# A change to a kernel

A Trainium2 kernel in raw Bass. Each change is traced through the code before it is run; then its result is given, and at the end why.

## The inputs

From the reference program:

~~~python
D_MODEL = 2048
BATCH = 1
SEQ = 128
DEPTH = 1
DEC_BATCH = 1
DEC_SEQ = 512
PAST_LEN = 128
GRID_W = 64
HEAD_DIM = 128
N_DIFF_HEADS = 8
DIFF_QK_DIM = HEAD_DIM // 2
N_GQA_HEADS = 8
N_GQA_KV_HEADS = 2
GQA_GROUP = N_GQA_HEADS // N_GQA_KV_HEADS
MIX_WIDTH = (N_DIFF_HEADS + N_GQA_HEADS) * HEAD_DIM
DIFF_QK_W = N_DIFF_HEADS * 2 * DIFF_QK_DIM
DIFF_V_W = N_DIFF_HEADS * HEAD_DIM
GQA_Q_W = N_GQA_HEADS * HEAD_DIM
GQA_KV_W = N_GQA_KV_HEADS * HEAD_DIM
IN_PROJ_W = 2 * DIFF_QK_W + DIFF_V_W + GQA_Q_W + 2 * GQA_KV_W
N_EXPERTS = 16
CAPACITY_FACTOR = 2
D_EXPERT = D_MODEL // 2
Q_BLOCK = 128
ROPE_THETA = 10000.0
NORM_EPS = 1e-6
N_MOD = 6
kernel_name = "hybrid_diff_gqa_ec_diffusion_step"
~~~

The reference program's inputs, by name, type and shape:

~~~text
x_prompt: float32 [1, 128, 2048]
x_sample: float32 [1, 512, 2048]
c: float32 [1, 2048]
cache_diff_k: float32 [1, 1, 128, 8, 2, 64]
cache_diff_v: float32 [1, 1, 128, 8, 128]
cache_gqa_k: float32 [1, 1, 128, 2, 128]
cache_gqa_v: float32 [1, 1, 128, 2, 128]
c_ctx: float32 [2048]
norm1_g: float32 [1, 2048]
norm2_g: float32 [1, 2048]
w_mod: float32 [1, 2048, 12288]
b_mod: float32 [1, 12288]
w_in: float32 [1, 2048, 4608]
w_out: float32 [1, 2048, 2048]
diff_lambda_q1: float32 [1, 64]
diff_lambda_k1: float32 [1, 64]
diff_lambda_q2: float32 [1, 64]
diff_lambda_k2: float32 [1, 64]
diff_subln_g: float32 [1, 128]
gqa_q_norm_g: float32 [1, 128]
gqa_k_norm_g: float32 [1, 128]
w_router: float32 [1, 2048, 16]
w_expert_gate: float32 [1, 16, 2048, 1024]
w_expert_up: float32 [1, 16, 2048, 1024]
w_expert_down: float32 [1, 16, 1024, 2048]
final_norm_g: float32 [2048]
~~~

## The kernel

This version passes the check below. Parts that the changes do not touch are left out, as marked.

~~~python
import math
from contextlib import ExitStack
import numpy as np
import concourse.bass as bass
from concourse import mybir
from concourse.alu_op_type import AluOpType as ALU
F32 = mybir.dt.float32
F32R = mybir.dt.float32r
BF16 = mybir.dt.bfloat16
U32 = mybir.dt.uint32
ACT = mybir.ActivationFunctionType
AX = mybir.AxisListType.X
# ... lines 13 to 15 left out
LAT, CTX = 512, 128
TOK = LAT + CTX
NT = TOK // P
TL = LAT // P
PAST = 128
NB = 512
HD = 128
DH, GH, KVH = 8, 8, 2
HEADS = DH + GH
GRP = GH // KVH
PROJ = 4608
VW = DH * HD + KVH * HD
NE = 16
DE = 1024
CL, CX = 2 * LAT // NE, 2 * CTX // NE
# ... lines 31 to 49 left out
NORM_BLOCKS = [b for b in ORDER if b >= 6]
KEY_BLOCKS = (8, 2, 3)
HALVES = 8 * len(ORDER)
PARTS = [(k, 2) for k in range(0, 16, 2)]
PART_CHUNKS = [2 * size for _, size in PARTS]
PART_AT = [sum(PART_CHUNKS[:i]) for i in range(len(PARTS) + 1)]
GROUPS = [f"A{i}" for i in range(len(PARTS))] + [2, 3, 4]
N_MODA = 2 * KC
assert PART_AT[-1] == N_MODA
N_MAC = 2 * KC
N_PAIRED = N_MODA + N_MAC
MACS_AT = [(), tuple(range(2, 16, 2)), tuple(range(0, 16, 2)), (0, 4, 6, 8, 10, 12, 14, 15),
           (*range(0, 16, 2), 15)] + [()] * 4
N_HALF = 2 * KC
HALVES_AT = [()] * 5 + [tuple(range(1, 16)), tuple(range(16)), (2,), ()]
HALF_FILLS = [len(range(i, N_HALF, 3)) for i in range(3)]
assert sum(map(len, MACS_AT)) == N_MAC and sum(map(len, HALVES_AT)) == N_HALF
LATE_AT = {1: 3, 2: 3, 3: 3, 4: 3, 5: 3, 6: 1, 7: 2, 8: 2, 9: 3, 10: 3, 11: 3, 12: 3,
           13: 3, 14: 3, 15: 2, 16: 2, 17: 3, 18: 3, 19: 3, 20: 3, 21: 3, 22: 3, 23: 2, 24: 2}
RAW_AT = {3: (0,), 4: (1,), 5: (2,), 6: (3, 4)}
FIRST_UNIT_K = 13
ROWS_EVEN = (6, 8, 10, 12, 14)
ROWS_AT = {7: (7, 9, 11, 12, 13), 8: (6, 8, 10, 11, 12)}
ROUTER_AT = {5: (0,), 7: (1, 2)}
LATE_SUM_AT = {7: 0, 13: 1, 19: 2, 26: 3}
assert sum(LATE_AT.values()) == 4 * KC
def make_units():
    diff = [(t, j) for t in range(TL) for j in range(DH)]
    gqa = [(t, DH + j) for t in range(TL) for j in range(DH)]
    diff.insert(10, (TL, 0))
    diff.insert(20, (TL, 4))
    gqa.insert(15, (TL, DH))
    gqa.insert(25, (TL, DH + 4))
    return [x for pair in zip(diff, gqa) for x in pair]
SEQ = make_units()
UNITS = len(SEQ)
AT = {(t, j + i): u for u, (t, j) in enumerate(SEQ) for i in range(4 if t == TL else 1)}
assert len(AT) == NT * HEADS and all((j < DH) == (u % 2 == 0) for (_, j), u in AT.items())
TURNED = [2, 0, 3, 1]
HI_AT = [10, 11, *range(10), *range(12, 16)]
SAME_BEFORE = [sum((j < DH) == (SEQ[u][1] < DH) for _, j in SEQ[:u]) for u in range(UNITS)]
TAILS = [sum(t < TL and j < DH for t, j in SEQ[:u + 1]) for u in range(UNITS)]
NORMED = sorted(((t, r) for t in range(NT) for r in range(2)), key=lambda x: AT[x[0], 4 * x[1] + 3])
def last_of(t, r):
    return AT[t, 4 * r + 3]
def make_turns():
    want = []
    for t in range(NT):
        want += [(last_of(t, r) + (5 if r < 2 else 3), t, r) for r in range(4)]
    at, after = {}, []
    for u, t, r in sorted(want):
        while u in at:
            u += 1
        if u < UNITS:
            at[u] = (t, r)
        else:
            after.append((t, r))
    return at, after
OT_AT, OT_AFTER = make_turns()
OT_LIST = [OT_AT[u] for u in sorted(OT_AT)] + OT_AFTER
assert len(OT_LIST) == 4 * NT and OT_AFTER == [(TL - 1, 3), (TL - 1, 1)]
def group_of(n):
    return max(i for i in range(len(PARTS)) if PART_AT[i] <= n) if n < N_MODA else len(PARTS) + (n - N_MODA) // KC
def place_in_group(n):
    i = group_of(n)
    return (n - PART_AT[i], PART_CHUNKS[i]) if n < N_MODA else (n % KC, KC)
def make_steps():
    def mods(*ns):
        return [("mod", n) for n in ns]
    def first(*ks, tiles=tuple(range(NT))):
        return [("projk", ORDER[0], k, tiles) for k in ks]
    def parts_of_rows(i, *splits):
        k0, size = PARTS[i]
        out = [("cols", i)]
        for j in range(size):
            out.append(("xsplit", k0 + j))
            out += [("split", u) for u in splits[j:j + 1]]
        return out
    def turned(t, *groups):
        return [("x", t, g) for g in groups]
# ... lines 130 to 141 stand in the diff
    for o, b in enumerate(ORDER):
        for k in range(14 if o == 0 else 0, KC):
            steps.append(("projk", b, k, tuple(range(NT))))
            if o == 0 and k in (14, 15):
# ... lines 146 to 152 stand in the diff
            later = [x for x in later if x[0] > 0]
            if k in MACS_AT[o]:
                steps.append(("mac", c))
                c += 1
                if c % KC == 0:
                    mi = group_of(c - 1)
                    later.append((4, ("macsum", mi)))
                    later.append((4, ("modcopy", mi)))
                    if GROUPS[mi] in (3, 4):
                        later.append((6, ("cols", mi)))
            if k in HALVES_AT[o]:
                steps.append(("half", piece))
                piece += 1
                if piece == KC:
                    later.append((3, ("halfsum", 0)))
                if piece == N_HALF:
                    later += [(10, ("halfsum", 1)), (10, ("modcopy", third)), (12, ("cols", third))]
            if o > 0 and ORDER[o - 1] in ROWS_BLOCKS and k in ROWS_AT.get(o, ROWS_EVEN):
                steps.append(("rows", ORDER[o - 1], ROWS_AT.get(o, ROWS_EVEN).index(k)))
            if (o, k) == (len(ORDER) - 1, FIRST_UNIT_K):
                steps.append(("first_unit",))
            if k % 2 == 1:
                u = 8 * o + k // 2
                if k == KC - 1:
                    steps.append(("block_out", b))
                if o == 1 and k == 1:
                    steps += [("split", u + HI_B - 1), ("shape", ORDER[0], 0)]
                if o > 0 and u + HI_B < HALVES:
                    steps.append(("split", u + HI_B))
                if (o, k) == (1, 5):
                    steps.append(("lam",))
                if k == KC - 1 and b in NORM_BLOCKS:
                    steps.append(("squares", b))
                if o > 0 and ORDER[o - 1] in ROWS_BLOCKS and k // 2 < NT and (o, k) != (1, 1):
                    steps.append(("shape", ORDER[o - 1], k // 2))
    assert piece == N_HALF and c == N_PAIRED and not later
    return steps
STEPS = make_steps()
def make_loads():
    order = [("mod", n) for n in range(4)] + [("proj", 0)]
    order += [("mod", n) for n in range(4, 10)] + [("proj", 1)]
    order += [("mod", n) for n in range(10, 18)] + [("proj", 2)]
    order += [("mod", n) for n in range(18, 26)] + [("proj", 3)]
    order += [("mod", n) for n in range(26, N_MODA)]
    return order + [("proj", c) for c in range(4, 4 * len(ORDER))]
LOADS = make_loads()
XP = [s for s in STEPS if s[0] in ("cvec", "vectors", "bmod", "paired", "cache", "x", "rows", "cols")]
def transposes_before(step):
    n = 0
    for s in XP:
        if s == step:
            return n
        n += 1
XP_TOTAL = len(XP)
def taken_by_act(step):
    if step[0] == "x":
        return step[2] == 3 or step[1] >= 2 and step[2] == 2
    return step[0] in ("rows", "cache")
XP_ACT = [taken_by_act(s) for s in XP]
XP_TAKES = [sum(a == XP_ACT[i] for a in XP_ACT[:i + 1]) for i in range(XP_TOTAL)]
XP_PAIRED = [i for i, s in enumerate(XP) if s[0] != "x"]
ROPED = [(b, t) for b in ROWS_BLOCKS for t in range(NT) if b >= 6 or t < TL]
def proj_count(b, t):
    return ORDER.index(b) * NT + t + 1
def build(nc, a, laid, outs):
    (x_prompt, x_sample, cvec, cache_dk, cache_dv, cache_gk, cache_gv, c_ctx, norm1_g, norm2_g, w_mod, b_mod,
     lq1, lk1, lq2, lk2, subln_g, qn_g, kn_g, w_router, final_g) = a
    y_prompt, y_sample, new_dk, new_dv, new_gk, new_gv = outs
    rope, w_mod_q, w_in_b, w_out_b, w_expert = laid
    ctx = ExitStack()
    with ctx:
        def sb(name, shape, dt=F32):
            return ctx.enter_context(nc.sbuf_tensor(name, shape, dt))
        def sem(name):
            return ctx.enter_context(nc.semaphore(name))
        acc_d = nc.dram_tensor("acc_d", [TOK, D], F32, kind="Internal").ap()
        x1_d = nc.dram_tensor("x1_d", [TOK, D + ROW_PAD], F32, kind="Internal").ap()
        gv_d = nc.dram_tensor("gv_d", [TOK, KVH * HD], F32, kind="Internal").ap()
        dv_d = nc.dram_tensor("dv_d", [TOK, NB], F32, kind="Internal").ap()
        mod_d = nc.dram_tensor("mod_d", [2, 2, D], F32, kind="Internal").ap()
        H0 = 0
        L0 = H0 + KC * TOK
        Q0 = L0 + KC * TOK
        K0 = Q0 + HEADS * TOK
        R0 = K0 + (DH + KVH) * (TOK + PAST)
        W0 = R0 + RING_B * SLOT
        B0 = W0 + HI_B * HALF
        END = B0 + 6016
        M0 = Q0 + DH * TOK
        def rounded_views(stage, runs):
            views, at_word = {}, 0
            with ExitStack() as laid:
                for name, offset, count, words in sorted(runs, key=lambda r: r[1]):
                    if offset > at_word:
                        laid.enter_context(nc.sbuf_tensor(f"{stage}_below_{name}", [P, offset - at_word], F32R))
                    views[name] = [laid.enter_context(nc.sbuf_tensor(f"{stage}_{name}{i}", [P, words], F32R))
                                   for i in range(count)]
                    at_word = offset + count * words
            return views
        OUT_AT = [R0, R0 + SLOT, K0 + HI_D * HALF, K0 + HI_D * HALF + SLOT]
        E_LAST = W0 + 7040
        UNIT_AT = [R0 + NB, L0 + SLOT, L0 + 3 * SLOT, K0, K0 + 2 * SLOT, L0 - SLOT]
        E_AT = [u + SLOT * i for u in UNIT_AT for i in range(2)]
        assert len(E_AT) == RING_E and E_LAST + SLOT == END and K0 + 4 * SLOT == R0 + NB and R0 + NB + 2 * SLOT == W0 + NB
        parts_B = rounded_views("B", [("x_hi", H0, KC, TOK), ("x_lo", L0, KC, TOK), ("w_lo", R0, RING_B, SLOT),
                                      ("w_hi", W0, HI_B, HALF)])
        parts_D = rounded_views("D", [("oT_hi", H0, HEADS, TOK), ("oT_lo", L0, HEADS, TOK), ("w_hi", K0, HI_D, HALF),
                                      ("w_lo2", OUT_AT[2], 1, SLOT), ("w_lo3", OUT_AT[3], 1, SLOT),
                                      ("w_lo0", OUT_AT[0], 1, SLOT), ("w_lo1", OUT_AT[1], 1, SLOT)])
        arena = sb("arena", [P, END])
        def at(off, *dims):
            v = arena[:, off:off + int(np.prod(dims))]
            if len(dims) == 2:
                v = v.rearrange("p (a b) -> p a b", a=dims[0])
            elif len(dims) == 3:
                v = v.rearrange("p (a b c) -> p a b c", a=dims[0], b=dims[1])
            elif len(dims) == 4:
                v = v.rearrange("p (a b c d) -> p a b c d", a=dims[0], b=dims[1], c=dims[2])
            return v
        xrows = at(Q0, NT, D)
        xT = at(L0, KC, TOK)
        junkA = at(W0, D)
        vrows = at(H0 + RING_A * SLOT, P)[0:32, :]
        brows = at(H0 + RING_A * SLOT + 128, P)[0:96, :]
        lamv = at(K0 + (DH + KVH - 1) * (TOK + PAST), 2, 2, DQ)
        prows = at(H0 + RING_A * SLOT + 256, 2 * P)[0:24, :]
        cdk_rows = at(Q0 + 2 * D, DH * HD)
        cgk_rows = at(K0 + DH * (TOK + PAST), KVH * HD)
        grows = at(H0 + RING_A * SLOT + 1792, P)[0:33, :]
        x_full = at(B0 + 4096, TOK)
        macs = at(Q0, 2, D)
        half_acc = [[at(Q0 + 2 * D, HALF), at(M0 + 2 * HALF, HALF)], [at(M0 + 3 * HALF, HALF), at(M0 + 4 * HALF, HALF)]]
        assert Q0 + 2 * D + HALF <= M0 and M0 + 5 * HALF <= K0
        assert 2 * D <= DH * TOK
        qT = at(Q0, HEADS, TOK)
        kT = at(K0, DH + KVH, TOK + PAST)
        V = at(H0, NT + 1, VW)
        assert (NT + 1) * VW == 12 * TOK
        ropeK = at(M0 + RING_M * SLOT, TL, 2, HD)
        ropeD = at(B0, TL, 2, DQ)
        ropeQ = at(B0 + 512, TL, 2, HD)
        prow = at(B0 + 1536, NT, NB)
        ry = at(B0 + 4096, NB)
        rz = at(B0 + 4608, NB)
        gains = at(B0 + 5120, 2, HD)
        mstage = at(B0 + 5376, NB)
        E = at(W0, 2, 2, TOK)
        PT = at(W0 + 2560, 2, TOK)
        orows = [at(W0 + 3840, HEADS, HD), at(H0 + 12 * TOK, HEADS, HD),
                 at(W0 + 6912, HEADS, HD)]
        assert 12 * TOK + HEADS * HD <= KC * TOK and W0 + 6912 + HEADS * HD <= END
        osq = at(W0 + 5888, DH * HD)
        oT = at(L0, HEADS, TOK)
        x1 = at(Q0, NT, D)
        G1 = at(W0, 2, D)
        gtmp = at(W0 + 4096, NB)
        LATE_BUF = [E_LAST, E_LAST + NB, K0 + HI_D * HALF + 2 * SLOT]
        assert LATE_BUF[2] + NB <= R0
        late_acc = at(E_LAST + 2 * NB, 2, NB)
        g2rows = at(E_LAST, P)
        logits_T = at(E_LAST + P, 3 * P)
        junkD = at(W0 + 4608, NB // 2).bitcast(BF16)
        wr = at(W0 + 4864, KC, NE)
        wrm = at(W0 + 5120, KC, 2, NE)
        logit = at(W0 + 5632, NT, NE)
        aff = at(W0 + 5712, NT, NE)
        tail_T = [at(W0 + 6304, NB)] + [at(W0 + 2048 + NB * i, NB) for i in range(3)] + [at(H0 + 6928, NB)]
        r_rows = at(W0 + 1280, NT, P)
        x1_cols = bass.AP(tensor=arena[:, :].tensor, offset=arena[:, Q0:END].offset,
                          ap=[[END, P], [1, (NT - 1) * D + P], [P, KC]])
        by_kind = at(W0 + 6816 + P, 3, NE)
        assert W0 + 6816 + P + 3 * NE <= E_LAST
        assert 6304 + NB <= 6816 and 2048 + 3 * NB <= 4096 and 1280 + NT * P <= 2048
        oT_hi, oT_lo = [parts_D["oT_hi"][i] for i in HI_AT], parts_D["oT_lo"]
        xs = at(H0, D + ROW_PAD)
        xsP = at(W0 + 4096, D)
        xstage = at(H0 + 2064, KC, CAP)
        xL = at(H0 + 3344, KC, CL)
        xC = at(H0 + 4368, KC, CXP)
        sg = [at(W0 + NB, NB), at(W0 + 2 * NB, NB), at(W0 + 6400, NB)]
        hid = [at(W0 + 3 * NB, DE // 4), at(W0 + 3 * NB + DE // 4, DE // 4), at(W0 + 6144, DE // 4)]
        assert W0 + 6400 + NB <= E_LAST
        FIRST = [(0, 2, 3), (2, 4, 7), (6, 6, 4), (12, 4, 5)]
        hT = [at(H0 + 6928 + DE // 4 * g, 8, 32) for g in range(3)]
        row_of, tile_of, off_of = [at(H0 + 7696 + NE * i, NE)[0:CAP, :] for i in range(3)]
        offs = at(H0 + 7744, CAP)[0:NE, :].bitcast(U32)
        xrow_out = at(H0 + 4880, D)
        assert 4880 + D <= 6928 and L0 - SLOT == H0 + 8192
        G2 = at(W0 + 2048, D)
        fgB = at(E_LAST, D)
        junkF = at(E_AT[1], D)
        finals = [x1[:, t, :] for t in range(NT)]
        ident = sb("ident", [P, P])
        vecT = sb("vecT", [P, 65])
        sublnT = sb("sublnT", [P, 1])
        bmodT = sb("bmodT", [P, 96])
        cT = sb("cT", [P, KC, 32])
        ctmp = sb("ctmp", [P, 32])
        pick = sb("pick", [P, 64])
        modT = sb("modT", [P, 6, 2, KC])
        A1 = sb("A1", [P, 2, KC])
        A2 = sb("A2", [P, 2, KC])
        lams = sb("lams", [P, 2])
        lame = sb("lame", [P, 2])
        neglam = sb("neglam", [P, 1])
        mhalf = sb("mhalf", [P, 8])
        ssx = sb("ssx", [P, NT])
        rstd = sb("rstd", [P, NT])
        ssg = sb("ssg", [P, NT, 4])
        rg = sb("rg", [P, NT, 4])
        mx = sb("mx", [P, 2])
# ... lines 364 to 367 left out
        sso = sb("sso", [P, 2, DH])
        ro = sb("ro", [P, 2, DH])
# ... lines 370 to 428 left out
        cache_in = sem("cache_in")
# ... lines 430 to 443 left out
        xp_done = sem("xp_done")
        act_took = sem("act_took")
# ... lines 446 to 533 left out
        def quarter_views(n):
            place = n if n < PLACES else 8 + n % PLACES
            if place in (4, 5, 13, 14):
                half = place - 4 if place < 8 else place - 13
                return at(K0, DH + KVH, TOK + PAST)[:, 4 * half:4 * (half + 1), 0:NB]
# ... lines 539 to 591 left out
        def unit(u):
            t, j = SEQ[u]
            nc_, keys = (2 if j < DH else 1), (LAT + PAST if t < TL else 4 * CTX)
            kh = j if j < DH else DH + (j - DH) // GRP
            scale = (DQ if j < DH else HD) ** -0.5
            return t, j, nc_, keys, kh, scale
        def is_diff(u):
            return SEQ[u][1] < DH
# ... lines 600 to 603 left out
        def key_head(j):
            return j if j < DH else DH + (j - DH) // GRP
# ... lines 606 to 636 left out
        def _(sp):
# ... lines 638 to 673 left out
            for cols, src in ((slice(DH * HD, VW), gv_d), (slice(0, NB), dv_d)):
                sp.dma_start(V[:, 0:TL, cols], src[0:LAT, :].rearrange("(t p) c -> p t c", p=P)).then_inc(v_in, 16)
                sp.dma_start(V[:, NT, cols], src[LAT:TOK, :]).then_inc(v_in, 16)
            sp.dma_start(V[:, TL, 0:DH * HD], cache_dv.rearrange("b o t h d -> (b o t) (h d)")).then_inc(v_in, 16)
            sp.dma_start(V[:, TL, DH * HD:VW], cache_gv.rearrange("b o t h d -> (b o t) (h d)")).then_inc(v_in, 16)
# ... lines 679 to 719 left out
        def _(pe):
# ... lines 721 to 727 left out
            def four_scored(u):
                _, _, comps, _, _, _ = unit(u)
                qs, ks = slice(P * TL, P * NT), slice(LAT + PAST, LAT + PAST + CTX)
# ... lines 731 to 759 left out
            for step in STEPS:
# ... lines 761 to 770 left out
                elif kind == "vectors":
# ... lines 772 to 774 left out
                elif kind == "bmod":
                    b = xp_bank(transposes_before(step))
                    pe.transpose(b[:, 0:96], brows[:, :], ident[0:96, 0:96]).then_inc(xp_done, 1)
                elif kind == "paired":
# ... lines 779 to 782 left out
                elif kind == "cache":
# ... lines 784 to 786 left out
                    for h in range(4 if step[1] < 2 else 2):
                        src = cdk_rows[:, HD * (4 * step[1] + h):HD * (4 * step[1] + h + 1)] if step[1] < 2 \
                            else cgk_rows[:, HD * h:HD * (h + 1)]
# ... lines 790 to 882 left out
            def prob_transposes(u):
# ... lines 884 to 891 left out
                if keys > 4 * P:
                    turned = len([v for v in OT_AT if v <= u])
                    if turned:
                        pe.wait_ge(ot_taken, turned)
# ... lines 896 to 1109 left out
            def expert(e, first):
                for i in range(6):
                    if first and i in (0, 1, 3):
# ... lines 1113 to 1117 left out
                    if first and i < 2:
# ... lines 1119 to 1152 left out
        def _(act):
# ... lines 1154 to 1158 left out
            def block_out(b):
# ... lines 1160 to 1163 left out
                for t in range(NT):
# ... lines 1165 to 1175 left out
                    if b in (8, 4):
                        act.wait_ge(proj_taken, NT * o + t + 1)
                        if b == 8:
                            act.dma_start(gv_d[P * t:P * (t + 1), :], prow[:, t, KVH * HD:]).then_inc(val_out, 16)
# ... lines 1180 to 1194 left out
            for step in STEPS:
# ... lines 1196 to 1214 left out
                elif kind == "modcopy":
# ... lines 1216 to 1223 left out
                elif kind == "split":
# ... lines 1225 to 1230 left out
                elif kind == "xsplit":
# ... lines 1232 to 1234 left out
                    for v, cols in ((0, slice(0, LAT)), (1, slice(LAT, TOK))):
# ... lines 1236 to 1240 left out
                elif kind == "rows":
# ... lines 1242 to 1251 left out
                    elif blk in (6, 7):
                        dst = qT[:, DH + 4 * (blk - 6):DH + 4 * (blk - 5), P * t:P * (t + 1)]
                    else:
                        col = P * t if t < TL else LAT + PAST
                        dst = kT[:, 4 * (blk - 2):4 * (blk - 1), col:col + P] if blk < 4 else kT[:, DH:DH + KVH, col:col + P]
# ... lines 1257 to 1259 left out
                elif kind == "cache":
# ... lines 1261 to 1263 left out
                    act.activation(kT[:, h0:h0 + n, LAT:LAT + PAST], b[:, 0:n * HD].rearrange("p (h t) -> p h t", h=n),
# ... lines 1265 to 1411 left out
        def _(pool):
# ... lines 1413 to 1457 left out
            pool.dma_start(cgk_rows, cache_gk.rearrange("b o t h d -> (b o t) (h d)")).then_inc(cache_in, 16)
# ... lines 1459 to 1462 left out
            for step in STEPS:
# ... lines 1464 to 1471 left out
                elif kind == "modcopy" and GROUPS[step[1]] == 2:
# ... lines 1473 to 1482 left out
                elif kind == "shape" and step[1] in KEY_BLOCKS and step[2] == TL:
                    b = step[1]
                    if b == 8:
                        pool.wait_ge(roped, ROPED.index((8, TL)) + 1)
                        dst, src = new_gk.rearrange("b o t h d -> (b o t) (h d)"), prow[:, TL, 0:KVH * HD]
# ... lines 1488 to 1493 left out
            pool.dma_start(new_dv.rearrange("b o t h d -> (b o t) (h d)"), V[:, NT, 0:DH * HD]).then_inc(v_out, 16)
            pool.dma_start(new_gv.rearrange("b o t h d -> (b o t) (h d)"), V[:, NT, DH * HD:VW]).then_inc(v_out, 16)
# ... lines 1496 to 1573 left out
        def _(dve):
            steps = [0]
            def link(ins):
                steps[0] += 1
                ins.then_inc(dve_step, 1)
                dve.wait_ge(dve_step, steps[0])
# ... lines 1580 to 1588 left out
            def mean_squares(b):
                W, h = (KVH * HD, KVH) if b == 8 else (NB, NB // HD)
# ... lines 1591 to 1599 left out
            def shape_rows(b, t):
# ... lines 1601 to 1604 left out
                W = KVH * HD if b == 8 else NB
# ... lines 1606 to 1719 left out
            for step in STEPS:
# ... lines 1721 to 1744 left out
                elif kind == "xn":
# ... lines 1746 to 1754 left out
                elif kind == "vectors":
# ... lines 1756 to 1760 left out
                elif kind == "bmod":
# ... lines 1762 to 1764 left out
                elif kind == "paired":
                    i = transposes_before(step)
                    b = take(i)[:, 0:48].rearrange("p (r q) -> p q r", r=2)
                    was_taken(dve, transposes_before(("bmod",)))
# ... lines 1769 to 1779 left out
                elif kind == "cols":
# ... lines 1781 to 1784 left out
                    if mi == 0:
                        was_taken(dve, transposes_before(("paired",)))
# ... lines 1787 to 1817 left out
                elif kind == "split":
# ... lines 1819 to 1822 left out
                elif kind == "xsplit":
# ... lines 1824 to 1828 left out
                    for v, cols in ((0, slice(0, LAT)), (1, slice(LAT, TOK))):
# ... lines 1830 to 1999 left out
            turned = bank(4)[0:CL, 0:2 * NE]
            dve.scalar_tensor_tensor(out=later, in0=turned[:, 0:NE], scalar=float(LAT // 2), in1=slots[:, 0, 0, :],
                                     op0=ALU.add, op1=ALU.subtract)
            link(dve.tensor_tensor(moved, turned[:, NE:2 * NE], slots[:, 0, 1, :], ALU.is_gt))
# ... lines 2004 to 2008 left out
            dve.tensor_tensor(gateC[0:CL, :], turned[:, NE:2 * NE], slots[:, 0, 1, :], ALU.max).then_inc(cols_ready, 1)
# ... lines 2010 to 2165 left out
def by_units(gate, up, down):
    first = [np.asarray(w)[0].reshape(NE, KC // 2, P, 1, 2 * DE) for w in (gate, up)]
    last = np.asarray(down)[0].reshape(NE, DE // P // 2, 2, P, D).transpose(0, 1, 3, 2, 4)
    return np.ascontiguousarray(np.concatenate([np.concatenate(first, axis=3), last], axis=1)).reshape(NE, -1, P, 2 * D)
# ... lines 2170 to 2173 left out
_OUTS = [(1, CTX, D), (1, LAT, D), (1, 1, CTX, DH, 2, DQ), (1, 1, CTX, DH, HD), (1, 1, CTX, KVH, HD),
         (1, 1, CTX, KVH, HD)]
# ... lines 2176 to 2196 left out
~~~

## The check

Each version is built for the chip and then run in the instruction-level simulator with its race detector on. The run must end, and the outputs must be finite and agree with the reference within bounds. A version can fail by a data race, a semaphore race, a deadlock, NaN or inf, wrong values, a read of memory that it has not written, or a refusal by the build. The simulator fills memory that was never written with NaN and refuses most reads of bytes that still belong to an earlier tile.

## Change 1, to the kernel above

~~~diff
--- before.py
+++ after.py
@@ -130,12 +130,13 @@
     steps = [("cvec",), ("sq", 0), ("ms", 0), ("xn", 0), ("sq", 1), ("ms", 1)] + turned(0, 0) + [("xn", 1)] + turned(0, 1)
     steps += [("sq", 2), ("ms", 2)] + turned(0, 2, 3) + [("xn", 2), ("sq", 3)] + turned(1, 0) + [("ms", 3)]
     steps += turned(1, 1, 2, 3) + [("xn", 3), ("sq", 4)] + turned(2, 0) + [("ms", 4)]
-    steps += turned(2, 1, 2, 3) + [("xn", 4), ("vectors",), ("bmod",), ("paired",)]
-    steps += turned(3, 0, 1, 2, 3) + mods(0) + turned(4, 0, 1, 2, 3) + mods(1, 2, 3)
-    steps += [("modcopy", 0), ("split", 0)] + parts_of_rows(0)
+    steps += turned(2, 1, 2, 3) + [("xn", 4)]
+    steps += turned(3, 0, 1, 2, 3) + [("vectors",), ("bmod",)] + mods(0) + turned(4, 0, 1, 2, 3) + [("paired",)]
+    steps += mods(1, 2, 3) + [("modcopy", 0)] + parts_of_rows(0, 0)
     for i in range(1, len(PARTS)):
         one, two, three, four = range(4 * i, 4 * i + 4)
-        steps += mods(one, two) + first(2 * i - 2) + mods(three) + [("split", i)] + mods(four) + [("modcopy", i)]
+        steps += (mods(one) + first(0) + mods(two) if i == 1 else mods(one, two) + first(2 * i - 2))
+        steps += mods(three) + [("split", i)] + mods(four) + [("modcopy", i)]
         steps += first(2 * i - 1, tiles=(0,)) + parts_of_rows(i) + first(2 * i - 1, tiles=tuple(range(1, NT)))
     piece, third = 0, len(GROUPS) - 1
     later, c = [], N_MODA
@@ -146,7 +147,7 @@
                 steps.append(("split", k - 6))
             if (o, k) == (0, 14):
                 steps.append(("tables",))
-            if o == 1 and k < 6 and k % 2 == 0:
+            if o == 2 and k in (1, 3, 5):
                 steps.append(("cache", k // 2))
             later = [(i - 1, s) for i, s in later]
             steps += [s for i, s in later if i == 0]
~~~

### Trace

1. Hunks in order.
 - Hunk 1a moves `("vectors",)` and `("bmod",)` behind the four turns of tile 3, and `("paired",)` behind the turns of tile 4. It touches `grows`, `brows`, `prows`, the XP banks, `xp_done` and `dve_took`.
 - Hunk 1b moves `("split", 0)` into `parts_of_rows(0, 0)`, between the two `xsplit` steps.
 - Hunk 1c moves `first(0)` between mods 4 and 5 when i is 1.
 - Hunk 2 moves `("cache", 0..2)` from o = 1, k = 0, 2, 4 to o = 2, k = 1, 3, 5. It touches `cdk_rows`, `cgk_rows`, `kT`, the XP banks and `cache_in`.

2. Hunk 1a: do the XP counts follow? `XP` is filtered from `STEPS`. `transposes_before`, `XP_ACT`, `XP_TAKES` and `XP_PAIRED` all derive from it, and PE, ACT, GpSimd and DVE loop over the same `STEPS`. Indices therefore move together. In `paired`, `was_taken(dve, transposes_before(("bmod",)))` names an earlier step in the new order too. `cols` with `mi == 0` waits on `paired`, which is still earlier because it precedes `mods(1, 2, 3)` and `("modcopy", 0)`. The source rows lie at H0 + RING_A*SLOT, away from `xrows`; delaying their reads matters only against a later writer of that region. The first `xsplit` still follows `paired`.

3. Hunks 1b and 1c: `parts_of_rows(0, 0)` has `splits == (0,)`. The list is cols 0, xsplit 0, split 0, xsplit 1. `first(0)` needs split 0 and xsplit 0, both earlier. For i = 1 the order is mod 4, projk k = 0, mods 5, 6, split 1, mod 7, modcopy 1, then projk k = 1 tile 0, whose split 1 is earlier. For i = 2 the else branch gives mods 8, 9 and projk k = 2; split 2 follows, as before. For i = 7, projk k = 12 and 13 come as before. No k is lost or doubled. Ring waits for these are left out.

4. Hunk 2, indices: k // 2 for k = 1, 3, 5 gives 0, 1, 2, so all three cache steps exist once each. The `cdk_rows` source spans Q0 + 4096 to Q0 + 5120. `macs` ends at Q0 + 4096, and `half_acc` starts in that place only with HALVES_AT, at o = 5. So `cdk_rows` survives until o = 2 as far as those two go.

5. `cgk_rows = at(K0 + DH * (TOK + PAST), KVH * HD)` is K0 + 8*768 = K0 + 6144, 256 words. `kT = at(K0, DH + KVH, TOK + PAST)` puts head 8 at exactly K0 + 6144. So `cgk_rows` is kT head 8, columns 0 to 255. Who writes those? The `rows` step of block 8: `kT[:, DH:DH + KVH, col:col + P]` with col = 128*t for tiles 0 to 3. Tile 0 hits columns 0 to 127, tile 1 columns 128 to 255.

6. When do block 8's rows run? `("rows", ORDER[o - 1], ...)` comes at k = 6, 8, 10, 12, 14 of the next block, except at o = 7 and 8, where `ROWS_AT` gives other k. The ORDER line is left out. Three printed facts point to ORDER[0] = 8: `KEY_BLOCKS = (8, 2, 3)`; `lam`, whose `lamv` is kT head 9, is placed at (1, 5), just ahead of rows at k = 6; and `quarter_views` keeps weights in heads 0 to 7, leaving only heads 8 and 9 free early. The shape of `ORDER[0]` at (1, 1) also shows that it is a rows block.

7. With that order, the old trip was cache 2 at (1, 4), then rows (8, 0) at (1, 6). ACT took the rows transpose after PE's `xp_done` for it, and PE had passed the cache steps first. The new trip is rows (8, 0) at (1, 6), rows (8, 1) at (1, 8), through (1, 14), then cache 2 at (2, 5). ACT writes head 8 before PE transposes `cgk_rows`.

8. Is the load ordered with that ACT write? `pool.dma_start(cgk_rows, ...).then_inc(cache_in, 16)` signals only `cache_in`. The Trainium skill's DMA page says the full completion increment is what shows that data has landed. The natural waiter is PE's cache step, now after the rows; the wait line is left out, and no printed ACT line waits on `cache_in`. The DMA write and the ACT write to head 8, columns 0 to 255, then have nothing between them.

9. Even if a hidden wait orders the load, PE would transpose roped keys of tiles 0 and 1 as the GQA cache, so kT[8:10, 512:640] would be finite and wrong. An XP bank wait probably orders that read after ACT, so the read itself need not be the race.

10. Weighing: the reordered prologue looks consistent. The moved cache steps leave `cgk_rows` live across block 8's key writes. The unordered DMA write against the ACT write is met first, so a data race is forecast, with wrong values next. The unseen ORDER line is the remaining doubt.

Verdict before the run: it fails with a data race (chance of passing: 13 in 100).

### Result

The version failed with a data race.

~~~text
RaceCondition: Single-core race (core 0)
WRITE(arena) without proper synchronization with prior op WRITE(arena) that updates cache_in to 32, but this WRITE only waited on cache_in >= 0. The prior op is SDMA packets on SWDGE queue 0 (qPoolDynamic) engines 0,1,2,3,4,5,6,7,8,9,10,11,12,13,14,15 (#17 on engine 0).
Prior Instruction I-8726 :  PL DMACopy out=[dt.float32@arena_set+36864:[[51584, 128], [1, 256]]] in=[dt.float32@in_cache_gqa_k_set:[[256, 128], [1, 256]]] queue=qPoolDynamic mode=Copy oob_is_err=True cce_op=AluOpType.bypass single_packet=False ant_dge_precooked=False  update:S[cache_in]+=16
Current Instruction I-7145 : ACT Activation wait:S[xp_done]>=33 out=[dt.float32@arena_set+36864:[[51584, 128], [768, 2], [1, 128]]] in=[dt.float32@ps_set+3072:[[4096, 128], [1, 256]], 0, 1, 0] func=ActivationFunctionType.Copy  update:S[act_took]++1
~~~

## Trying a fix

Steps 5 to 8 found it. Offset 36864 is K0 + 6144: `cgk_rows` and `kT` head 8. I-8726 loads there; I-7145, waiting for `xp_done` 33, writes tile 0's keys. `cache` must precede those rows; the `o == 2` line is the fault.

~~~diff
--- before.py
+++ after.py
@@ -148,5 +148,5 @@
             if (o, k) == (0, 14):
                 steps.append(("tables",))
-            if o == 2 and k in (1, 3, 5):
+            if o == 1 and k in (1, 3, 5):
                 steps.append(("cache", k // 2))
             later = [(i - 1, s) for i, s in later]
~~~

The cache steps fall at (1, 1), (1, 3) and (1, 5), before the first rows step at (1, 6). That transpose becomes number 36 of `xp_done`, behind PE's reads of `cgk_rows`, so the load and reads precede ACT's key write. The order 0, 1, 2 and the total stay. Cache 2 still precedes `lam`. The remaining risk is a left-out wait tied to even k, or wrong values from the reordered prologue; both look small. Chance of passing: 87 in 100.

The patched version passed the check.

The run confirms that with cache at (1, 1), (1, 3) and (1, 5) the race is gone and the outputs agree; the patched version was not run on a chip. The patch cures the fault but gives up the move to o = 2. The first try's "`cache` must precede those rows" is too wide: only cache step 2 reads `cgk_rows`, while steps 0 and 1 read `cdk_rows`. Even for step 2 it holds only while `cgk_rows` shares head 8; a separate buffer would also serve. Whether steps 0 and 1 alone could move to o = 2 was not run, and it turns on which cache step holds PE's `cache_in` wait, a left-out line. The prologue hunks were run only together.

## Why change 1 failed

The deciding rule rests on the Trainium skill's DMA page, by which only the full semaphore count shows that a DMA's data has landed: a write over a DMA's destination must be ordered behind that landing. Before the change, a cache step no later than (1, 4) likely carried PE's `cache_in` wait (that line is left out), and ACT's `xp_done` wait for the later rows inherited it.

A chip would likely be harmed (not run): even with the DMA landed early, PE would transpose block 8's keys as the cache.

The trace in hindsight. Recounted, a detail is false: step 3 gives `projk` k = 1 the split 1, but `HALVES = 8 * len(ORDER)` and `u = 8 * o + k // 2` make one split cover two k, so k = 0 and 1 use split 0, k = 2 uses split 1, and each still comes earlier. Steps 5 to 8 decided it. Step 6 inferred ORDER[0] = 8 from other printed lines, since the ORDER line is left out; the two-head write with stride 768 settles that, and the count agrees: 1 + 20 + 3 + 8 = 32 XP steps precede the first rows step, no cache step among them. Step 8's PE wait and step 9's XP bank wait rest on left-out lines; the message settles only that ACT had no wait on `cache_in` behind its write, neither its own nor one inherited through `xp_done`. Step 9's second fault, wrong cache values, was not reached; the patched version lacks it, since its cache step 2 reads `cgk_rows` before block 8's keys overwrite it. Step 3's ring waits stay unseen, though the patched version passed with the same prologue order.

To carry over. When a consumer is moved later in a schedule, compute the addresses of its source buffer and list every write into them between the old and new place; an early consumer may have been the only link ordering a DMA fill before the buffer's reuse.
